# A change to a kernel

A Trainium2 kernel in Tile for eight cores. Each change is traced through the code before it is run; then its result is given, and at the end why.

## The inputs

From the reference program:

~~~python
D_MODEL = 1024
BATCH = 1
SEQ = 1024
DEPTH = 1
MEM_LEN = 256
HG_HEADS = 4
HG_DK = 128
HG_DV = 128
HG_WIDTH = HG_HEADS * HG_DV
HG_CHUNK = 64
SG_GROUPS = 4
SG_DIM = 128
SG_WIDTH = SG_GROUPS * SG_DIM
SG_CHUNK = 128
MIX_WIDTH = HG_WIDTH + SG_WIDTH
IN_WIDTH = 4 * HG_WIDTH + 2 * SG_WIDTH
X_HEADS = 4
X_HEAD_DIM = D_MODEL // X_HEADS
D_FF = 2816
ALPHA = (2.0 * DEPTH) ** 0.25
BETA = (8.0 * DEPTH) ** -0.25
LN_EPS = 1e-5
kernel_name = "hybrid_hgrn2_sgu_macaron_deepnorm"
_drawn_inputs = setup_float32
def setup_float32(seed: int = 0) -> dict:
    key = jax.random.key(0)
    ks = iter(jax.random.split(key, 48))
    L = DEPTH
    def nrm(shape, scale):
        return jax.random.normal(next(ks), shape, jnp.float32) * scale
    def gain(shape):
        return 1.0 + nrm(shape, 0.05)
    def bias(shape):
        return nrm(shape, 0.01)
    d_in = D_MODEL ** -0.5
    f_in = D_FF ** -0.5
    return {
        "x": nrm((BATCH, SEQ, D_MODEL), 1.0),
        "mem": nrm((BATCH, MEM_LEN, D_MODEL), 1.0),
        "ffn1_w_gate": nrm((L, D_MODEL, D_FF), d_in),
        "ffn1_w_up": nrm((L, D_MODEL, D_FF), d_in),
        "ffn1_w_down": nrm((L, D_FF, D_MODEL), f_in * BETA),
        "ln1_g": gain((L, D_MODEL)),
        "ln1_b": bias((L, D_MODEL)),
        "w_in": nrm((L, D_MODEL, IN_WIDTH), d_in),
        "hg_lb_logits": nrm((DEPTH + 1, HG_HEADS, HG_DK), 0.5),
        "hg_norm_g": gain((L, HG_DV)),
        "sg_ln_g": gain((L, SG_GROUPS, SG_DIM)),
        "sg_ln_b": bias((L, SG_GROUPS, SG_DIM)),
        "sg_w_s": nrm((L, SG_GROUPS, SG_CHUNK, SG_CHUNK), SG_CHUNK ** -0.5),
        "sg_b_s": gain((L, SG_GROUPS, SG_CHUNK)),
        "w_out": nrm((L, MIX_WIDTH, D_MODEL), (MIX_WIDTH ** -0.5) * BETA),
        "ln2_g": gain((L, D_MODEL)),
        "ln2_b": bias((L, D_MODEL)),
        "mem_ln_g": gain((L, D_MODEL)),
        "mem_ln_b": bias((L, D_MODEL)),
        "xa_w_q": nrm((L, D_MODEL, D_MODEL), d_in),
        "xa_w_k": nrm((L, D_MODEL, D_MODEL), d_in),
        "xa_w_v": nrm((L, D_MODEL, D_MODEL), d_in * BETA),
        "xa_w_o": nrm((L, D_MODEL, D_MODEL), d_in * BETA),
        "ln3_g": gain((L, D_MODEL)),
        "ln3_b": bias((L, D_MODEL)),
        "ffn2_w_gate": nrm((L, D_MODEL, D_FF), d_in),
        "ffn2_w_up": nrm((L, D_MODEL, D_FF), d_in),
        "ffn2_w_down": nrm((L, D_FF, D_MODEL), f_in * BETA),
        "ln4_g": gain((L, D_MODEL)),
        "ln4_b": bias((L, D_MODEL)),
    }
def setup_float32(seed=0):
    import zlib
    import numpy as np
    out = dict(_drawn_inputs(seed))
    spreads = {}
    factors = {'ln1_b': 4.805,
     'hg_norm_g': 5.016,
     'sg_ln_g': 7.085,
     'sg_ln_b': 30.206,
     'sg_b_s': 5.238,
     'ln2_b': 5.637,
     'mem_ln_g': 8.0,
     'mem_ln_b': 41.0,
     'ln3_b': 5.657,
     'ln4_b': 5.86}
    for name, (base, spread) in spreads.items():
        noise = np.random.default_rng([zlib.crc32(name.encode()), seed]).standard_normal(out[name].shape)
        drawn = base * np.exp(spread * noise) if base else spread * noise
        out[name] = __import__('jax').numpy.asarray(drawn.astype(out[name].dtype))
    for name, factor in factors.items():
        out[name] = (out[name] * factor).astype(out[name].dtype)
    return out
def setup_inputs():
    return {k: jnp.asarray(v).astype(jnp.bfloat16) for k, v in setup_float32(0).items()}
~~~

## The kernel

This version passes the check below. Parts that the changes do not touch are left out, as marked.

~~~python
import numpy as np
from concourse import bass, mybir
from concourse.libnrt import PhysicalAddress, get_dma_mask_from_physical, logical_to_physical_core_id
F32 = mybir.dt.float32
BF16 = mybir.dt.bfloat16
U16 = mybir.dt.uint16
AF = mybir.ActivationFunctionType
OP = mybir.AluOpType
AX = mybir.AxisListType
P = 128
KB = 8
KORD = (4, 5, 6, 0, 7, 1, 2, 3)
D = 1024
ALPHA = 2.0 ** 0.25
EPS = 1e-5
EPS_R = EPS / (ALPHA * ALPHA)
BIG = 1e34
def input_shard_spec():
    tok2 = ("core_a", "core_b")
    all8 = ("core_a", "core_b", "hbm")
    return {
        "x": (None, tok2, None),
        "ffn1_w_gate": (None, None, "hbm"),
        "ffn1_w_up": (None, None, "hbm"),
        "ffn1_w_down": (None, "hbm", None),
        "ffn2_w_gate": (None, None, "hbm"),
        "ffn2_w_up": (None, None, "hbm"),
        "ffn2_w_down": (None, "hbm", None),
        "xa_w_k": (None, None, all8),
        "xa_w_v": (None, None, all8),
    }
def kernel(tc, ins, outs):
    nc = tc.nc
    V, A, T, G, S = nc.vector, nc.scalar, nc.tensor, nc.gpsimd, nc.sync
    out = outs[0]
    before = np.zeros((8 * P, 8), np.float32)
# ... lines 37 to 40 left out
    with ExitStack() as st:
        cst = st.enter_context(tc.tile_pool(name="cst", bufs=1))
        wp = st.enter_context(tc.tile_pool(name="wp", bufs=10))
        act = st.enter_context(tc.tile_pool(name="act", bufs=1))
        rot = st.enter_context(tc.tile_pool(name="rot", bufs=2))
        pmm = st.enter_context(tc.tile_pool(name="pmm", bufs=4, space=bass.MemoryType.PSUM))
        py = st.enter_context(tc.tile_pool(name="py", bufs=1, space=bass.MemoryType.PSUM))
        ptr = st.enter_context(tc.tile_pool(name="ptr", bufs=2, space=bass.MemoryType.PSUM))
        def mm_bank(shape, dt=F32):
            return pmm.tile(shape, dt, tag="mm", name="mm")
        def tr_bank(shape):
            return ptr.tile(shape, BF16, tag="tr", name="tr")
        def ybank():
            return [py.tile([P, 512], F32, tag=f"y{h}", name=f"y{h}") for h in range(2)]
        COLS = ((0, 512), (512, 896), (896, 1024))
        def ypieces(y, z):
            return [y[0][:], y[1][:, 0:384], z[:, 0:P]]
        fz = cst.tile([P, 512], BF16, name="fz")
        V.memset(fz[:], 0.0)
        def fill(n):
            ps = mm_bank([P, 512])
            for i in range(n):
                m = T.matmul(ps[:], lhsT=fz[:, 0:P], rhs=fz[:], start=True, stop=True)
                if i == 0:
                    tc.keep_in_program_order(m)
        part_mine = act.tile([P, D], BF16, name="part_mine")
        part_recv = act.tile([P, D], BF16, name="part_recv")
        kv_mine = act.tile([P, 512], BF16, name="kv_mine")
        kv_all = act.tile([P, 8, 512], BF16, name="kv_all")
        be_mine = act.tile([P, 4], F32, name="be_mine")
        be_all = act.tile([P, 8, 4], F32, name="be_all")
        st_mine = act.tile([P, 2, 256], BF16, name="st_mine")
        st_all = [act.tile([P, 8, 256], BF16, name=f"st_all{i}") for i in range(2)]
        o_mine = act.tile([P, D], BF16, name="o_mine")
        o_all = act.tile([P, 7, D], BF16, name="o_all")
        cc = st.enter_context(tc.collective(
            replica_groups=[list(range(8))],
            shared_outs=[part_recv[:], kv_all[:], be_all[:], st_all[0][:], st_all[1][:], o_all[:]], sems=15))
        s_part, s_kv, s_be, s_st0, s_st1, s_h3, s_part2, *s_o = cc.sems
        region = [None]
        def order(*engines):
            if region[0] is not None:
                region[0].__exit__(None, None, None)
            region[0] = tc.manual_schedule(engines=set(engines)) if engines else None
            if engines:
                region[0].__enter__()
        PE, ACT, DVE, POOL = (mybir.EngineType.PE, mybir.EngineType.Activation, mybir.EngineType.DVE,
                              mybir.EngineType.Pool)
        order(PE)
        xin = [act.tile([P, D], BF16, tag="tmp", bufs=8, name="xin") for _ in range(2)]
        for b in range(2):
            S.dma_start(out=xin[b][:], in_=ins["x"][0, b * P:(b + 1) * P, :])
        pid_a = A.partition_id()
        pid_v = V.partition_id()
        issued, depth = [], 3
        def load(out, in_):
            d = S.dma_start(out=out, in_=in_)
            if len(issued) >= depth:
                tc.add_manual_dep(d.ins, issued[-depth].ins.name, mybir.DependencyInfo(
                    mybir.DependencyClass.Sync, mybir.DependencyReason.DATA), reason="pace")
            issued.append(d)
        def wtile():
            return wp.tile([P, 4096], BF16, tag="w", name="w")
        wg, wu, wd = ins["ffn1_w_gate"], ins["ffn1_w_up"], ins["ffn1_w_down"]
        f1_gu = []
        for p in range(6):
# ... lines 107 to 114 left out
            if p == 1:
                memt = act.tile([P, 2, D], BF16, tag="m6", name="memt")
                load(out=memt[:], in_=ins["mem"][0].rearrange("(b p) d -> p b d", p=P))
        def load_rows(w, r0, nb):
            t = wtile()
            tv = t[:].rearrange("p (b n) -> p b n", b=4)
            for b0 in range(0, nb, 2):
                b1 = min(b0 + 2, nb)
                load(out=tv[:, b0:b1, :],
                     in_=w[r0 + b0 * P:r0 + b1 * P, :].rearrange("(b p) n -> p b n", p=P))
            return tv
        def load_cols(w, c0, n):
            t = wtile()
            tv = t[:].rearrange("p (k n) -> p k n", k=KB)
            for k0 in (0, 4):
                load(out=tv[:, k0:k0 + 4, 0:n],
                     in_=w[k0 * P:(k0 + 4) * P, c0:c0 + n].rearrange("(k p) n -> p k n", p=P))
            return tv
# ... lines 133 to 135 left out
        for j, nm in enumerate(("xa_w_k", "xa_w_v")):
            load(out=wkvv[:, j], in_=ins[nm][0].rearrange("(k p) n -> p k n", p=P))
        sgw = act.tile([P, 4, P], BF16, name="sgw")
        load(out=sgw[:], in_=ins["sg_w_s"][0].rearrange("g t s -> t g s"))
        w_in = ins["w_in"][0]
        w_f = load_cols(w_in, 512, 512)
        w_iv = load_cols(w_in, 1024, 512)
# ... lines 143 to 146 left out
        w_g = load_cols(w_in, 1536, 512)
        w_o = [load_rows(ins["w_out"][0], b * 512, 4) for b in range(2)]
        w_xq = [load_cols(ins["xa_w_q"][0], b * 512, 512) for b in range(2)]
        depth = 3
        w_xo = [load_rows(ins["xa_w_o"][0], b * 512, 4) for b in range(2)]
        f2 = []
        for i in range(3):
            nb = 4 if i < 2 else 3
            f2.append((load_cols(ins["ffn2_w_gate"][0], i * 512, nb * P),
                       load_cols(ins["ffn2_w_up"][0], i * 512, nb * P)))
        f2_d = [load_rows(ins["ffn2_w_down"][0], b * P, min(4, 11 - b)) for b in (0, 4, 8)]
        ident = cst.tile([P, P], BF16, name="ident")
        G.memset(ident[:], 0.0)
        G.affine_select(out=ident[:], in_=ident[:], compare_op=OP.not_equal, fill=1.0, base=0,
                        pattern=[[-1, P]], channel_multiplier=1)
        tri = cst.tile([P, P], BF16, name="tri")
        G.memset(tri[:], 1.0)
        G.affine_select(out=tri[:], in_=tri[:], compare_op=OP.is_ge, fill=0.0, base=0,
                        pattern=[[1, P]], channel_multiplier=-1)
        ones = cst.tile([P, P], BF16, name="ones")
        G.memset(ones[:], 1.0)
        epsr = cst.tile([P, 2], F32, name="epsr")
        G.memset(epsr[:], EPS_R)
        mhalf = cst.tile([P, 4], F32, name="mhalf")
        G.memset(mhalf[:], -0.5)
        segc = cst.tile([P, 4, 8], F32, name="segc")
        G.memset(segc[:], 1.0)
        G.memset(segc[:, :, 0:1], 0.0)
        segm = cst.tile([P, 4, P], BF16, name="segm")
        G.memset(segm[:], 1.0)
        G.memset(segm[:, :, 0:1], 0.0)
        rows = cst.tile([P, P], BF16, name="rows")
        G.memset(rows[:], 0.0)
        names = [("ln1_g", 8), ("ln1_b", 8), ("ln2_g", 8), ("ln2_b", 8), ("ln3_g", 8), ("ln3_b", 8),
                 ("mem_ln_g", 8), ("mem_ln_b", 8), ("hg_lb_logits", 8), ("sg_ln_g", 4), ("sg_ln_b", 4), ("hg_norm_g", 1)]
        col = {}
        r = 0
        for nm, n in names:
            ap = ins[nm]
            if nm == "hg_lb_logits":
                src = ap.rearrange("a h d -> (a h) d")
            elif nm in ("sg_ln_g", "sg_ln_b"):
                src = ap[0]
            elif nm == "hg_norm_g":
                src = ap[0:1, :]
            else:
                src = ap[0].rearrange("(k p) -> k p", p=P)
            G.dma_start(out=rows[r:r + n, :], in_=src)
            col[nm] = r
            r += n
        bsb = act.tile([P, 4, P], BF16, name="bsb")
        G.dma_start(out=bsb[:].rearrange("p g c -> p (g c)"),
                    in_=ins["sg_b_s"][0].rearrange("g c -> (g c)").unsqueeze(0).to_broadcast([P, 512]))
        ln4r = cst.tile([1, 2, D], BF16, name="ln4r")
        G.dma_start(out=ln4r[:, 0, :], in_=ins["ln4_g"][0:1, :])
        G.dma_start(out=ln4r[:, 1, :], in_=ins["ln4_b"][0:1, :])
        ln4 = cst.tile([P, 2, D], BF16, name="ln4")
        pid_g = G.partition_id()
        bef = cst.tile([P, 8], F32, name="bef")
        G.dma_start(out=bef[:], in_=before_t[bass.ds(pid_g * P, P), :])
        xT = act.tile([P, KB, 256], BF16, tag="x4", name="xT")
        off_a = (pid_a % 2, 1 - pid_a % 2)
        off_v = (pid_v % 2, 1 - pid_v % 2)
        fill(6)
        for b in range(2):
            for hf in range(2):
                tp = tr_bank([P, 4, P])
                for k in range(4):
                    T.transpose(tp[:, k, :], xin[b][:, (hf * 4 + k) * P:(hf * 4 + k + 1) * P], ident[:])
                if hf == 0:
                    V.tensor_copy(out=xT[:, 0:4, bass.ds(off_v[1 - b] * P, P)], in_=tp[:])
                else:
                    A.copy(out=xT[:, 4:8, bass.ds(off_a[1 - b] * P, P)], in_=tp[:])
            fill(2)
        def ln_stats(y, eps, between=None):
            stt = rot.tile([P, 3, 6], F32, tag="bst", name="bst")
            for i, t in enumerate(y):
                V.bn_stats(out=stt[:, i, :], in_=t)
            mv = rot.tile([P, 2], F32, tag="mv", name="mv")
            V.bn_aggr(out=mv[:], in_=stt[:, 0:len(y), :].rearrange("p a b -> p (a b)"))
            rs = rot.tile([P, 2], F32, tag="rs", name="rs")
            V.tensor_scalar(out=mv[:, 1:2], in0=mv[:, 1:2], scalar1=eps, scalar2=None, op0=OP.add)
            G.tensor_tensor(out=rs[:, 0:1], in0=mv[:, 1:2], in1=mhalf[:, 0:1], op=OP.pow)
            if between is not None:
                between()
            V.tensor_scalar(out=rs[:, 1:2], in0=mv[:, 0:1], scalar1=rs[:, 0:1], scalar2=-1.0,
                            op0=OP.mult, op1=OP.mult)
            return mv, rs
        def ln_norm(y, mv, rs):
            n = rot.tile([P, D], BF16, tag="nrm", bufs=3, name="nrm")
            c = 512
            for t in y[1:]:
                w = t.shape[-1]
                V.tensor_scalar(out=n[:, c:c + w], in0=t, scalar1=mv[:, 0:1], scalar2=rs[:, 0:1],
                                op0=OP.subtract, op1=OP.mult)
                c += w
            A.activation(out=n[:, 0:512], in_=y[0], func=AF.Identity, scale=rs[:, 0:1], bias=rs[:, 1:2])
            return n
        def ln_out(n, gn, bn, dst, c0=0, dve=True):
            for hf in (1, 0):
                tp = tr_bank([P, 4, P])
# ... lines 248 to 258 left out
        def ln_T(y, eps, gn, bn, dst, which):
            n = ln_norm(y, *ln_stats(y, eps))
            fill(6)
            bc = []
            for hf in range(2):
                ps = mm_bank([P, 512])
                m = T.matmul(ps[:], lhsT=ones[0:1, :], rhs=ln4r[:, which, hf * 512:hf * 512 + 512], start=True, stop=True)
                tc.keep_in_program_order(m)
                bc.append(ps)
            ln_out(n, gn, bn, dst)
            for hf in range(2):
                A.copy(out=ln4[:, which, hf * 512:hf * 512 + 512], in_=bc[hf][:])
        hT = act.tile([P, 11, 256], BF16, tag="h7", name="hT")
        h1T = act.tile([P, KB, P], BF16, tag="hres", bufs=2, name="h1T")
        mT = act.tile([P, KB, 256], BF16, name="mT")
        mem_n = []
        for p in range(6):
            if p == 2:
                order(PE, ACT, DVE)
                prm = cst.tile([P, P], F32, name="prm")
                tp = tr_bank([P, 4, P])
                T.transpose(tp[:, 0, :], rows[:], ident[:])
                V.tensor_copy(out=prm[:], in_=tp[:, 0, :])
                def pc(nm, i):
                    return prm[:, col[nm] + i:col[nm] + i + 1]
            if p in (2, 3):
                my = [memt[:, p - 2, 0:512], memt[:, p - 2, 512:1024]]
                mem_n.append(ln_norm(my, *ln_stats(my, EPS)))
            if p in (3, 4):
                ln_out(mem_n[p - 3], "mem_ln_g", "mem_ln_b", mT, (p - 3) * P)
            nb = 2 if p < 5 else 1
            gp = mm_bank([P, 2, 256])
            up = mm_bank([P, 2, 256])
            for dst, j in ((gp, 0), (up, 1)):
                for b in range(nb):
                    for k in range(KB):
                        T.matmul(dst[:, b, :], lhsT=f1_gu[p][:, j, k, b * P:(b + 1) * P], rhs=xT[:, k, :],
                                 start=(k == 0), stop=(k == KB - 1))
            sg = rot.tile([P, 2, 256], F32, tag="sg", name="sg")
            A.activation(out=sg[:, 0:nb], in_=gp[:, 0:nb], func=AF.Silu)
            V.scalar_tensor_tensor(out=hT[:, 2 * p:2 * p + nb, :], in0=sg[:, 0:nb], scalar=0.5 / ALPHA,
                                   in1=up[:, 0:nb], op0=OP.mult, op1=OP.mult)
        kt = act.tile([P, 4, 4, P], BF16, tag="m6", name="kt")
        sc = act.tile([P, 4, P], BF16, name="sc")
        G.memset(kt[:], 0.0)
        G.memset(sc[:], 0.0)
        lb = cst.tile([P, 3, 4], F32, name="lb")
        lo = col["hg_lb_logits"]
        V.tensor_tensor(out=lb[:, 1, :], in0=prm[:, lo + 4:lo + 8], in1=prm[:, lo:lo + 4], op=OP.subtract)
        A.activation(out=lb[:, 2, :], in_=lb[:, 1, :], func=AF.Exp)
        V.tensor_scalar(out=lb[:, 2, :], in0=lb[:, 2, :], scalar1=1.0, scalar2=None, op0=OP.add)
        V.reciprocal(out=lb[:, 0, :], in_=lb[:, 2, :])
        V.tensor_scalar(out=lb[:, 1, :], in0=lb[:, 0, :], scalar1=-1.0, scalar2=1.0, op0=OP.mult, op1=OP.add)
        V.tensor_scalar(out=lb[:, 2, :], in0=lb[:, 1, :], scalar1=-1.0, scalar2=None, op0=OP.mult)
        sgl = act.tile([P, 4], F32, name="sgl")
        V.tensor_scalar(out=sgl[:], in0=prm[:, col["sg_ln_g"]:col["sg_ln_g"] + 4], scalar1=1.0 / ALPHA, scalar2=None,
                        op0=OP.mult)
        def ffn1_down(dst, hf, c0, first, last):
            for b in range(11):
                T.matmul(dst[:], lhsT=hT[:, b, c0:c0 + P], rhs=f1_d[b // 4][:, b % 4, hf * 512:hf * 512 + 512],
                         start=(first and b == 0), stop=(last and b == 10), skip_group_check=True)
        for hf in range(2):
            yp = mm_bank([P, 512])
            ffn1_down(yp, hf, 0, True, True)
            if hf == 0:
                A.copy(out=part_mine[:, 0:512], in_=yp[:])
            else:
                V.tensor_copy(out=part_mine[:, 512:1024], in_=yp[:])
        def to_partner(dst, src, sem):
            for arm in tc.SwitchCoreId([POOL], n=128):
                me = arm.pa.phys
                pa = PhysicalAddress.from_phys(me ^ 1)
                cc.remote_dma(dst, src, remote_sem=sem, pid=pa.pnc, routing_id=pa.rid,
                              dma_engine_mask=get_dma_mask_from_physical(me, me ^ 1))
            cc.wait_inc(sem, 16, acquire=[dst])
        to_partner(part_recv[:], part_mine[:], s_part)
        def residual(dst, c0, c1, src, t0):
            for kk in range(c0 // P, c1 // P):
                T.matmul(dst[:, kk * P - c0:(kk + 1) * P - c0], lhsT=src[:, kk, t0:t0 + P], rhs=ident[:],
                         start=(kk == c0 // P), stop=False, skip_group_check=True)
        def own(dst, c0, c1):
            for b in range(11):
                T.matmul(dst, lhsT=hT[:, b, P:2 * P], rhs=f1_d[b // 4][:, b % 4, c0:c1],
                         start=False, stop=False, skip_group_check=True)
        def add_part(dst, c0, c1):
            T.matmul(dst, lhsT=ident[:], rhs=part_recv[:, c0:c1], start=False, stop=True, skip_group_check=True)
        z = mm_bank([P, 512])
        y = ypieces(ybank(), z)
        for i in range(3):
# ... lines 348 to 354 left out
        wT = act.tile([P, 4, P], BF16, name="wT")
        tp = tr_bank([P, 4, P])
        for g in range(4):
            T.transpose(tp[:, g, :], sgw[:, g, :], ident[:])
        mv1, rs1 = ln_stats(y, EPS_R, lambda: V.tensor_tensor(
            out=wT[:], in0=tp[:], in1=tri[:].unsqueeze(1).to_broadcast([P, 4, P]), op=OP.mult))
# ... lines 361 to 369 left out
        A.copy(out=kv_mine[:], in_=kvp[:])
        def proj_T_h(ps, w, src, heads):
            for h in heads:
                for k in KORD:
                    T.matmul(ps[:, h, :], lhsT=w[:, k, h * P:(h + 1) * P], rhs=src[:, k, :],
                             start=(k == KORD[0]), stop=(k == KORD[-1]))
        def proj_T(w, src):
            ps = mm_bank([P, 4, P])
            proj_T_h(ps, w, src, range(4))
            return ps
        def proj_arriving(blocks, src):
            yb = ybank()
            started = set()
            for k in KORD:
                for first, dst, w in blocks:
                    T.matmul(dst, lhsT=w(k), rhs=src[:, k, :], start=(first and k == KORD[0]), stop=(k == KORD[-1]),
                             skip_group_check=True)
                for i, (c0, c1) in enumerate(COLS[0:2]):
                    if c0 <= k * P < c1:
                        T.matmul(yb[i][:, k * P - c0:(k + 1) * P - c0], lhsT=src[:, k, :], rhs=ident[:],
                                 start=(i not in started), stop=False, skip_group_check=True)
                        started.add(i)
            return yb
        def out_part(dst, c0, c1, w, src, kks, last):
            for kk in kks:
                T.matmul(dst, lhsT=src[:, kk, :], rhs=w[kk // 4][:, kk % 4, c0:c1],
                         start=False, stop=(last and kk == kks[-1]), skip_group_check=True)
        def out_last(yb, w, src, kks, done):
            z = mm_bank([P, 512])
            y = ypieces(yb, z)
            for i in range(2):
                out_part(y[i], *COLS[i], w, src, kks, True)
            residual(y[2], *COLS[2], done, 0)
            out_part(y[2], *COLS[2], w, src, range(KB), True)
            return y
        def proj_tok(w, src):
            ps = mm_bank([P, 512])
            for k in range(KB):
                T.matmul(ps[:], lhsT=src[:, k, :], rhs=w[:, k, :], start=(k == 0), stop=(k == KB - 1))
            return ps
        order(PE, ACT, DVE, POOL)
        sig = act.tile([P, 4, P], F32, tag="tmp", bufs=8, name="sig")
        lf = act.tile([P, 4, P], F32, tag="tmp", bufs=8, name="lf")
        kk_ = act.tile([P, 4, P], F32, name="kk_")
        bcs = act.tile([P, 4, P], F32, name="bcs")
        iv = act.tile([P, 512], BF16, name="iv")
        dke = act.tile([P, 4, P], F32, tag="tmp", bufs=8, name="dke")
        kdT = act.tile([P, 4, P], BF16, name="kdT")
        bm_ = act.tile([P, 4, 4, 32], F32, tag="tmp", bufs=8, name="bm_")
        es = [act.tile([P, 4, P], F32, tag="ke", bufs=4, name="ke") for _ in range(4)]
        eb = act.tile([P, 4, P], F32, tag="tmp", bufs=8, name="eb")
        qh = act.tile([P, 4, P], BF16, name="qh")
        qt = act.tile([P, 4, P], BF16, name="qt")
        kd = act.tile([P, 4, P], BF16, name="kd")
        vg = act.tile([P, 4, P], F32, tag="tmp", bufs=8, name="vg")
        uT = act.tile([P, 4, P], F32, tag="tmp", bufs=8, name="uT")
        rp = mm_bank([P, 4, P])
        T.matmul(rp[:].rearrange("p g t -> p (g t)"), lhsT=ones[:], rhs=wT[:].rearrange("p g t -> p (g t)"),
                 start=True, stop=True)
        fp = mm_bank([P, 4, P])
        yb = proj_arriving([(h == 0, fp[:, h, :], lambda k, h=h: w_f[:, k, h * P:(h + 1) * P]) for h in range(4)], h1T)
        sgb = act.tile([P, 4, P], F32, name="sgb")
        for g in range(4):
            V.scalar_tensor_tensor(out=sgb[:, g, :], in0=rp[:, g, :], scalar=pc("sg_ln_b", g), in1=bsb[:, g, :],
                                   op0=OP.mult, op1=OP.add)
        ivp = proj_tok(w_iv, h1T)
        qp = proj_T(w_q, h1T)
        A.activation(out=sig[:], in_=fp[:], func=AF.Tanh, scale=0.5)
        V.tensor_scalar(out=sig[:], in0=sig[:], scalar1=0.5, scalar2=0.5, op0=OP.mult, op1=OP.add)
        for hh in range(2):
            hs = slice(2 * hh, 2 * hh + 2)
            for h in (2 * hh, 2 * hh + 1):
                V.tensor_scalar(out=lf[:, h, :], in0=sig[:, h, :], scalar1=lb[:, 1, h:h + 1], scalar2=lb[:, 0, h:h + 1],
                                op0=OP.mult, op1=OP.add)
            A.activation(out=lf[:, hs, :], in_=lf[:, hs, :], func=AF.Ln)
        for hh in range(2):
            hs = slice(2 * hh, 2 * hh + 2)
            V.tensor_tensor_scan(out=bcs[:, hs, :].rearrange("p h t -> p (h t)"),
                                 data0=segm[:, hs, :].rearrange("p h t -> p (h t)"),
                                 data1=lf[:, hs, :].rearrange("p h t -> p (h t)"), initial=0.0, op0=OP.mult, op1=OP.add)
        for h in range(4):
            G.tensor_scalar(out=kk_[:, h, :], in0=sig[:, h, :], scalar1=lb[:, 2, h:h + 1], scalar2=lb[:, 1, h:h + 1],
                            op0=OP.mult, op1=OP.add)
        V.tensor_copy(out=be_mine[:], in_=bcs[:, :, P - 1])
        inc = cc.remote_dma_broadcast_einops(be_all[:], be_mine[:], remote_sem=s_be, repeat="R p f -> S p R f")
# ... lines 455 to 457 left out
        def ke_sub(E, i):
            n = 32 * (i + 1)
            E.tensor_tensor(out=es[i][:, :, 0:n], in0=bcs[:, :, 0:n], in1=mid[:, :, i:i + 1].to_broadcast([P, 4, n]),
                            op=OP.subtract)
        def ke_exp(i):
            n = 32 * (i + 1)
            A.activation(out=es[i][:, :, 0:n], in_=es[i][:, :, 0:n], func=AF.Exp, scale=-1.0)
        def ke_mul(i):
            n = 32 * (i + 1)
            V.scalar_tensor_tensor(out=kt[:, i, :, 0:n], in0=es[i][:, :, 0:n], scalar=BIG, in1=kk_[:, :, 0:n],
                                   op0=OP.min, op1=OP.mult)
        ke_sub(V, 3)
        ke_sub(V, 2)
        G.tensor_tensor(out=bm_[:], in0=b4, in1=mid.unsqueeze(3).to_broadcast([P, 4, 4, 32]), op=OP.subtract)
        ke_sub(G, 1)
        ke_sub(G, 0)
        for hh in range(2):
            hs = slice(2 * hh, 2 * hh + 2)
            for h in (2 * hh, 2 * hh + 1):
                A.activation(out=dke[:, h, :], in_=bcs[:, h, :], func=AF.Exp, scale=-1.0, bias=bcs[:, h, P - 1:P])
            V.tensor_tensor(out=kdT[:, hs, :], in0=dke[:, hs, :], in1=kk_[:, hs, :], op=OP.mult)
        A.copy(out=iv[:], in_=ivp[:])
        vp = mm_bank([P, 512])
        for k0 in (0, 4):
# ... lines 482 to 485 left out
            for h in (k0 // 2, k0 // 2 + 1):
                T.transpose(tp[:, h % 2, :], kdT[:, h, :], ident[:])
            V.tensor_copy(out=kd[:, hs, :], in_=tp[:])
        uu = mm_bank([P, 4, P])
        proj_T_h(uu, w_u, h1T, (0,))
        upp = mm_bank([P, 4, P])
        for h in range(4):
            T.matmul(upp[:, h, :], lhsT=kd[:, h, :], rhs=iv[:, h * P:(h + 1) * P], start=True, stop=True)
        A.activation(out=bm_[:], in_=bm_[:], func=AF.Exp)
        A.activation(out=eb[:], in_=bcs[:], func=AF.Exp)
        for i, sem in enumerate((s_st0, s_st1)):
            A.copy(out=st_mine[:, i, :], in_=upp[:, 2 * i:2 * i + 2, :].rearrange("p h d -> p (h d)"))
            inc = cc.remote_dma_broadcast_einops(st_all[i][:], st_mine[:, i, :], remote_sem=sem, repeat="R p f -> S p R f")
# ... lines 499 to 501 left out
        proj_T_h(uu, w_u, h1T, (1,))
        gp = proj_tok(w_g, h1T)
        for i in (3, 2, 1, 0):
            ke_exp(i)
        V.scalar_tensor_tensor(out=qt[:], in0=bm_[:].rearrange("p h i t -> p h (i t)"), scalar=BIG, in1=qp[:],
                               op0=OP.min, op1=OP.mult)
        bmk = act.tile([P, 4, 8], F32, name="bmk")
        pre = act.tile([P, 4, 8], F32, name="pre")
        wgt = act.tile([P, 4, 8], F32, name="wgt")
        V.tensor_tensor(out=bmk[:], in0=be_all[:].rearrange("p c h -> p h c"),
                        in1=bef[:].unsqueeze(1).to_broadcast([P, 4, 8]), op=OP.mult)
        V.tensor_tensor_scan(out=pre[:].rearrange("p h c -> p (h c)"), data0=segc[:].rearrange("p h c -> p (h c)"),
                             data1=bmk[:].rearrange("p h c -> p (h c)"), initial=0.0, op0=OP.mult, op1=OP.add)
        V.tensor_tensor(out=pre[:], in0=pre[:, :, 7:8].to_broadcast([P, 4, 8]), in1=pre[:], op=OP.subtract)
        A.activation(out=wgt[:], in_=pre[:], func=AF.Exp)
        V.tensor_tensor(out=qh[:], in0=eb[:], in1=qp[:], op=OP.mult)
        for i in (3, 2, 1, 0):
            ke_mul(i)
        V.tensor_tensor(out=wgt[:], in0=wgt[:], in1=bef[:].unsqueeze(1).to_broadcast([P, 4, 8]), op=OP.mult)
        scp = mm_bank([P, 4, P])
        for h in range(4):
            for i in range(4):
                T.matmul(scp[:, h, 32 * i:32 * i + 32], lhsT=kt[:, i, h, :], rhs=qt[:, h, 32 * i:32 * i + 32],
                         start=True, stop=True)
        proj_T_h(uu, w_u, h1T, (2, 3))
        gt = act.tile([P, 512], F32, tag="tmp", bufs=8, name="gt")
        gs_ = act.tile([P, 4, P], F32, tag="tmp", bufs=8, name="gs_")
        ub = act.tile([P, 4, P], F32, tag="tmp", bufs=8, name="ub")
        ug = act.tile([P, 4, P], F32, tag="tmp", bufs=8, name="ug")
        sq = act.tile([P, 4, P], F32, tag="tmp", bufs=8, name="sq")
        vst = act.tile([P, 4, 6], F32, name="vst")
        vmv = act.tile([P, 4, 2], F32, name="vmv")
        vrs = act.tile([P, 4], F32, name="vrs")
        vn = act.tile([P, 4, P], BF16, name="vn")
        us = act.tile([P, 7, 4, P], BF16, tag="h7", name="us")
        ss = act.tile([P, 4], F32, name="ss")
        rr = act.tile([P, 4], F32, name="rr")
        oa = act.tile([P, 4, P], BF16, name="oa")
        mixT = act.tile([P, 8, P], BF16, name="mixT")
        A.activation(out=vg[:], in_=vp[:].rearrange("p (g c) -> p g c", g=4), func=AF.Gelu_apprx_tanh)
        A.activation(out=gt[:], in_=gp[:], func=AF.Tanh, scale=0.5)
        A.activation(out=uT[:], in_=uu[:], func=AF.Gelu_apprx_tanh)
        V.copy_predicated(out=sc[:], mask=tri[:].bitcast(U16).unsqueeze(1).to_broadcast([P, 4, P]), data=scp[:])
        for g in range(4):
            V.bn_stats(out=vst[:, g, :], in_=vg[:, g, :])
        for g in range(4):
            V.bn_aggr(out=vmv[:, g, :], in_=vst[:, g, :])
        V.tensor_scalar(out=vrs[:], in0=vmv[:, :, 1], scalar1=EPS, scalar2=None, op0=OP.add)
        G.tensor_tensor(out=vrs[:], in0=vrs[:], in1=mhalf[:], op=OP.pow)
        ops = [mm_bank([P, 2, P]) for _ in range(2)]
        for h in range(4):
            T.matmul(ops[h // 2][:, h % 2, :], lhsT=sc[:, h, :], rhs=iv[:, h * P:(h + 1) * P], start=(h % 2 == 0),
                     stop=False, skip_group_check=True)
        def scaled_states(pr_, engines):
            for n, e in enumerate(engines):
                c, h = n // 2, 2 * pr_ + n % 2
                src, w = st_all[pr_][:, c, (n % 2) * P:(n % 2 + 1) * P], wgt[:, h, c:c + 1]
                if e == "A":
                    A.activation(out=us[:, c, h, :], in_=src, func=AF.Copy, scale=w)
                else:
                    (G if e == "G" else V).tensor_scalar(out=us[:, c, h, :], in0=src, scalar1=w, scalar2=None, op0=OP.mult)
        def add_states(pr_):
            for c in range(7):
                for h in (2 * pr_, 2 * pr_ + 1):
                    T.matmul(ops[pr_][:, h % 2, :], lhsT=qh[:, h, :], rhs=us[:, c, h, :], start=False, stop=(c == 6),
                             skip_group_check=True)
        def squares(pr_):
            for h in (2 * pr_, 2 * pr_ + 1):
                A.activation(out=sq[:, h, :], in_=ops[pr_][:, h % 2, :], func=AF.Square, accum_out=ss[:, h:h + 1])
        def rms(pr_):
            hs = slice(2 * pr_, 2 * pr_ + 2)
            V.tensor_scalar(out=rr[:, hs], in0=ss[:, hs], scalar1=1.0 / P, scalar2=EPS, op0=OP.mult, op1=OP.add)
            G.tensor_tensor(out=rr[:, hs], in0=rr[:, hs], in1=mhalf[:, hs], op=OP.pow)
        def gate(pr_):
            for h in (2 * pr_, 2 * pr_ + 1):
                V.scalar_tensor_tensor(out=oa[:, h, :], in0=ops[pr_][:, h % 2, :], scalar=rr[:, h:h + 1],
                                       in1=gs_[:, h, :], op0=OP.mult, op1=OP.mult)
        def to_mix(pr_):
            tp = tr_bank([P, 2, P])
            for h in (2 * pr_, 2 * pr_ + 1):
                T.transpose(tp[:, h % 2, :], oa[:, h, :], ident[:])
            V.tensor_scalar(out=mixT[:, 2 * pr_:2 * pr_ + 2, :], in0=tp[:], scalar1=pc("hg_norm_g", 0),
                            scalar2=0.5 / ALPHA, op0=OP.mult, op1=OP.mult)
        fill(4)
        scaled_states(0, "VAVVAVAVVAVAVA")
        add_states(0)
        fill(2)
        for g in range(4):
            G.tensor_scalar(out=vn[:, g, :], in0=vg[:, g, :], scalar1=vmv[:, g, 0:1], scalar2=vrs[:, g:g + 1],
                            op0=OP.subtract, op1=OP.mult)
        G.tensor_tensor(out=ub[:], in0=uT[:], in1=sgb[:], op=OP.mult)
        for g in range(4):
            A.activation(out=ug[:, g, :], in_=uT[:, g, :], func=AF.Copy, scale=sgl[:, g:g + 1])
        scaled_states(1, "VVAVVVAVVVAVVA")
        V.scalar_tensor_tensor(out=gs_[:].rearrange("p h d -> p (h d)"), in0=gt[:], scalar=1.0, in1=gp[:],
                               op0=OP.add, op1=OP.mult)
        add_states(1)
        sp = mm_bank([P, 4, P])
        for g in range(4):
            T.matmul(sp[:, g, :], lhsT=vn[:, g, :], rhs=wT[:, g, :], start=True, stop=True)
        squares(0)
        squares(1)
        rms(0)
        V.tensor_tensor(out=ug[:], in0=sp[:], in1=ug[:], op=OP.mult)
        rms(1)
        V.scalar_tensor_tensor(out=mixT[:, 4:8, :], in0=ub[:], scalar=1.0 / ALPHA, in1=ug[:], op0=OP.mult, op1=OP.add)
        fill(3)
        A.activation(out=epsr[:, 1:2], in_=epsr[:, 0:1], func=AF.Exp)
        y0, y1 = yb[0][:], yb[1][:, 0:384]
        gate(0)
        out_part(y0, *COLS[0], w_o, mixT, (4, 5, 6, 7), False)
        to_mix(0)
        gate(1)
        out_part(y1, *COLS[1], w_o, mixT, (4, 5, 6, 7), False)
        to_mix(1)
        out_part(y0, *COLS[0], w_o, mixT, (0, 1), False)
        out_part(y1, *COLS[1], w_o, mixT, (0, 1), False)
        y = out_last(yb, w_o, mixT, (2, 3), h1T)
        h2T = act.tile([P, KB, P], BF16, tag="hres", bufs=2, name="h2T")
        ln_T(y, EPS_R, "ln2_g", "ln2_b", h2T, 0)
        order(PE, ACT, DVE)
        qT = act.tile([P, 8, P], BF16, tag="tmp", bufs=8, name="qT")
        mx = act.tile([P, 4], F32, name="mx")
        sm = act.tile([P, 4], F32, name="sm")
        pr = act.tile([P, 4, 256], BF16, tag="tmp", bufs=8, name="pr")
        pn = act.tile([P, 4, 256], BF16, tag="tmp", bufs=8, name="pn")
        pT = act.tile([P, 4, 2, P], BF16, tag="tmp", bufs=8, name="pT")
        oT = act.tile([P, 8, P], BF16, tag="tmp", bufs=8, name="oT")
        def q_head(h):
            ps = mm_bank([P, 2, P])
            for e in range(2):
                j = 2 * (h % 2) + e
                for k in KORD:
                    T.matmul(ps[:, e, :], lhsT=w_xq[h // 2][:, k, j * P:(j + 1) * P], rhs=h2T[:, k, :],
                             start=(k == KORD[0]), stop=(k == KORD[-1]))
            A.activation(out=qT[:, 2 * h:2 * h + 2, :], in_=ps[:], func=AF.Copy, scale=1.0 / 16)
        def score(h):
            ps = mm_bank([P, 256])
            for e in range(2):
                T.matmul(ps[:], lhsT=qT[:, 2 * h + e, :], rhs=kv_all[:, 2 * h + e, 0:256], start=(e == 0), stop=(e == 1))
            V.tensor_reduce(out=mx[:, h:h + 1], in_=ps[:], axis=AX.X, op=OP.max, negate=True)
            return ps
        def soft(h, ps):
            A.activation(out=pr[:, h, :], in_=ps[:], func=AF.Exp, bias=mx[:, h:h + 1], accum_out=sm[:, h:h + 1])
        def norm(h):
            V.reciprocal(out=sm[:, h:h + 1], in_=sm[:, h:h + 1])
            V.tensor_scalar(out=pn[:, h, :], in0=pr[:, h, :], scalar1=sm[:, h:h + 1], scalar2=1.0 / ALPHA,
                            op0=OP.mult, op1=OP.mult)
        def p_trans(h):
            tp = tr_bank([P, 2, P])
            for mb in range(2):
                T.transpose(tp[:, mb, :], pn[:, h, mb * P:(mb + 1) * P], ident[:])
            V.tensor_copy(out=pT[:, h], in_=tp[:])
        def pv(h):
            ps = mm_bank([P, 2, P])
            for e in range(2):
                for mb in range(2):
                    T.matmul(ps[:, e, :], lhsT=kv_all[:, 2 * h + e, 256 + mb * P:256 + (mb + 1) * P],
                             rhs=pT[:, h, mb, :], start=(mb == 0), stop=(mb == 1))
            A.copy(out=oT[:, 2 * h:2 * h + 2, :], in_=ps[:])
# ... lines 662 to 691 left out
        h3T = act.tile([P, KB, P], BF16, tag="hres", bufs=2, name="h3T")
# ... lines 693 to 696 left out
        h2f = act.tile([P, 11, 256], BF16, tag="h7", name="h2f")
        def gate_up(i, src, c0):
# ... lines 699 to 709 left out
            sg = rot.tile([P, 4, P], F32, tag="sg", name="sg")
# ... lines 711 to 714 left out
        def down(dst, c0, c1, t0, first):
            for b in range(11):
                T.matmul(dst, lhsT=h2f[:, b, t0:t0 + P], rhs=f2_d[b // 4][:, b % 4, c0:c1],
                         start=(first and b == 0), stop=(first and b == 10), skip_group_check=True)
# ... lines 719 to 730 left out
        A.activation(out=epsr[:, 1:2], in_=epsr[:, 0:1], func=AF.Sqrt)
# ... lines 732 to 739 left out
        stt = rot.tile([P, 3, 6], F32, tag="bst", name="bst")
        for i in range(3):
            V.bn_stats(out=stt[:, i, :], in_=y[i])
        mv = rot.tile([P, 2], F32, tag="mv", name="mv")
        V.bn_aggr(out=mv[:], in_=stt[:].rearrange("p a b -> p (a b)"))
        rs = rot.tile([P, 2], F32, tag="rs", name="rs")
        A.activation(out=rs[:, 0:1], in_=mv[:, 1:2], func=AF.Sqrt, bias=epsr[:, 0:1])
        of = act.tile([P, D], F32, tag="x4", name="of")
        def centre(c0, c1):
            for i, (p0, p1) in enumerate(COLS):
                a, b = max(c0, p0), min(c1, p1)
                if a < b:
                    V.scalar_tensor_tensor(out=of[:, a:b], in0=y[i][:, a - p0:b - p0], scalar=mv[:, 0:1],
                                           in1=ln4[:, 0, a:b], op0=OP.subtract, op1=OP.mult)
        def scale(c0, c1):
            V.scalar_tensor_tensor(out=o_mine[:, c0:c1], in0=of[:, c0:c1], scalar=rs[:, 1:2], in1=ln4[:, 1, c0:c1],
                                   op0=OP.mult, op1=OP.add)
        centre(0, 256)
        V.reciprocal(out=rs[:, 1:2], in_=rs[:, 0:1])
# ... lines 759 to 768 left out
            def phys(r):
                return logical_to_physical_core_id(arm.logical - rank + r, arm.node_id_4)
# ... lines 771 to 791 left out
~~~

## The check

Each version is built for the chip and then run in the instruction-level simulator with its race detector on. The run must end, and the outputs must be finite and agree with the reference within bounds. A version can fail by a data race, a semaphore race, a deadlock, NaN or inf, wrong values, a read of memory that it has not written, or a refusal by the build. The simulator fills memory that was never written with NaN and refuses most reads of bytes that still belong to an earlier tile. Tile gives a tile its slot at its first write; tiles of one tag take their slots in the order in which the code first writes them, while other ready work may be reordered; a deadlock over slots is found when the kernel is built.

## Change 1, to the kernel above

~~~diff
--- before.py
+++ after.py
@@ -178,15 +178,13 @@
         rows = cst.tile([P, P], BF16, name="rows")
         G.memset(rows[:], 0.0)
         names = [("ln1_g", 8), ("ln1_b", 8), ("ln2_g", 8), ("ln2_b", 8), ("ln3_g", 8), ("ln3_b", 8),
-                 ("mem_ln_g", 8), ("mem_ln_b", 8), ("hg_lb_logits", 8), ("sg_ln_g", 4), ("sg_ln_b", 4), ("hg_norm_g", 1)]
+                 ("mem_ln_g", 8), ("mem_ln_b", 8), ("hg_lb_logits", 8), ("hg_norm_g", 1)]
         col = {}
         r = 0
         for nm, n in names:
             ap = ins[nm]
             if nm == "hg_lb_logits":
                 src = ap.rearrange("a h d -> (a h) d")
-            elif nm in ("sg_ln_g", "sg_ln_b"):
-                src = ap[0]
             elif nm == "hg_norm_g":
                 src = ap[0:1, :]
             else:
@@ -194,9 +192,11 @@
             G.dma_start(out=rows[r:r + n, :], in_=src)
             col[nm] = r
             r += n
-        bsb = act.tile([P, 4, P], BF16, name="bsb")
-        G.dma_start(out=bsb[:].rearrange("p g c -> p (g c)"),
-                    in_=ins["sg_b_s"][0].rearrange("g c -> (g c)").unsqueeze(0).to_broadcast([P, 512]))
+        sgr = act.tile([P, 2, 512], BF16, name="sgr")
+        for i, nm in enumerate(("sg_ln_g", "sg_ln_b")):
+            G.dma_start(out=sgr[:, i, :], in_=ins[nm][0].rearrange("g c -> (g c)").unsqueeze(0).to_broadcast([P, 512]))
+        bsr = act.tile([1, 512], BF16, name="bsr")
+        G.dma_start(out=bsr[:], in_=ins["sg_b_s"][0].rearrange("g c -> (g c)").unsqueeze(0))
         ln4r = cst.tile([1, 2, D], BF16, name="ln4r")
         G.dma_start(out=ln4r[:, 0, :], in_=ins["ln4_g"][0:1, :])
         G.dma_start(out=ln4r[:, 1, :], in_=ins["ln4_b"][0:1, :])
@@ -310,9 +310,6 @@
         V.reciprocal(out=lb[:, 0, :], in_=lb[:, 2, :])
         V.tensor_scalar(out=lb[:, 1, :], in0=lb[:, 0, :], scalar1=-1.0, scalar2=1.0, op0=OP.mult, op1=OP.add)
         V.tensor_scalar(out=lb[:, 2, :], in0=lb[:, 1, :], scalar1=-1.0, scalar2=None, op0=OP.mult)
-        sgl = act.tile([P, 4], F32, name="sgl")
-        V.tensor_scalar(out=sgl[:], in0=prm[:, col["sg_ln_g"]:col["sg_ln_g"] + 4], scalar1=1.0 / ALPHA, scalar2=None,
-                        op0=OP.mult)
         def ffn1_down(dst, hf, c0, first, last):
             for b in range(11):
                 T.matmul(dst[:], lhsT=hT[:, b, c0:c0 + P], rhs=f1_d[b // 4][:, b % 4, hf * 512:hf * 512 + 512],
@@ -423,15 +420,8 @@
         kd = act.tile([P, 4, P], BF16, name="kd")
         vg = act.tile([P, 4, P], F32, tag="tmp", bufs=8, name="vg")
         uT = act.tile([P, 4, P], F32, tag="tmp", bufs=8, name="uT")
-        rp = mm_bank([P, 4, P])
-        T.matmul(rp[:].rearrange("p g t -> p (g t)"), lhsT=ones[:], rhs=wT[:].rearrange("p g t -> p (g t)"),
-                 start=True, stop=True)
         fp = mm_bank([P, 4, P])
         yb = proj_arriving([(h == 0, fp[:, h, :], lambda k, h=h: w_f[:, k, h * P:(h + 1) * P]) for h in range(4)], h1T)
-        sgb = act.tile([P, 4, P], F32, name="sgb")
-        for g in range(4):
-            V.scalar_tensor_tensor(out=sgb[:, g, :], in0=rp[:, g, :], scalar=pc("sg_ln_b", g), in1=bsb[:, g, :],
-                                   op0=OP.mult, op1=OP.add)
         ivp = proj_tok(w_iv, h1T)
         qp = proj_T(w_q, h1T)
         A.activation(out=sig[:], in_=fp[:], func=AF.Tanh, scale=0.5)
@@ -526,13 +516,12 @@
         proj_T_h(uu, w_u, h1T, (2, 3))
         gt = act.tile([P, 512], F32, tag="tmp", bufs=8, name="gt")
         gs_ = act.tile([P, 4, P], F32, tag="tmp", bufs=8, name="gs_")
-        ub = act.tile([P, 4, P], F32, tag="tmp", bufs=8, name="ub")
-        ug = act.tile([P, 4, P], F32, tag="tmp", bufs=8, name="ug")
         sq = act.tile([P, 4, P], F32, tag="tmp", bufs=8, name="sq")
         vst = act.tile([P, 4, 6], F32, name="vst")
         vmv = act.tile([P, 4, 2], F32, name="vmv")
         vrs = act.tile([P, 4], F32, name="vrs")
         vn = act.tile([P, 4, P], BF16, name="vn")
+        wTs = sgw
         us = act.tile([P, 7, 4, P], BF16, tag="h7", name="us")
         ss = act.tile([P, 4], F32, name="ss")
         rr = act.tile([P, 4], F32, name="rr")
@@ -582,30 +571,33 @@
                 T.transpose(tp[:, h % 2, :], oa[:, h, :], ident[:])
             V.tensor_scalar(out=mixT[:, 2 * pr_:2 * pr_ + 2, :], in0=tp[:], scalar1=pc("hg_norm_g", 0),
                             scalar2=0.5 / ALPHA, op0=OP.mult, op1=OP.mult)
-        fill(4)
+        sp = mm_bank([P, 4, P])
+        T.matmul(sp[:].rearrange("p g t -> p (g t)"), lhsT=ones[0:1, :], rhs=bsr[:], start=True, stop=False,
+                 skip_group_check=True)
+        for g in range(4):
+            T.matmul(sp[:, g, :], lhsT=sgr[:, 1, g * P:(g + 1) * P], rhs=wT[:, g, :], start=False, stop=False,
+                     skip_group_check=True)
+        fill(2)
         scaled_states(0, "VAVVAVAVVAVAVA")
         add_states(0)
+        for g in range(4):
+            V.tensor_scalar(out=wTs[:, g, :], in0=wT[:, g, :], scalar1=vrs[:, g:g + 1], scalar2=None, op0=OP.mult)
+        for g in range(4):
+            V.scalar_tensor_tensor(out=vn[:, g, :], in0=vg[:, g, :], scalar=vmv[:, g, 0:1],
+                                   in1=sgr[:, 0, g * P:(g + 1) * P], op0=OP.subtract, op1=OP.mult)
         fill(2)
         for g in range(4):
-            G.tensor_scalar(out=vn[:, g, :], in0=vg[:, g, :], scalar1=vmv[:, g, 0:1], scalar2=vrs[:, g:g + 1],
-                            op0=OP.subtract, op1=OP.mult)
-        G.tensor_tensor(out=ub[:], in0=uT[:], in1=sgb[:], op=OP.mult)
-        for g in range(4):
-            A.activation(out=ug[:, g, :], in_=uT[:, g, :], func=AF.Copy, scale=sgl[:, g:g + 1])
-        scaled_states(1, "VVAVVVAVVVAVVA")
-        V.scalar_tensor_tensor(out=gs_[:].rearrange("p h d -> p (h d)"), in0=gt[:], scalar=1.0, in1=gp[:],
-                               op0=OP.add, op1=OP.mult)
+            T.matmul(sp[:, g, :], lhsT=vn[:, g, :], rhs=wTs[:, g, :], start=False, stop=True, skip_group_check=True)
+        scaled_states(1, "AVAGAVAAVGAVAV")
         add_states(1)
-        sp = mm_bank([P, 4, P])
-        for g in range(4):
-            T.matmul(sp[:, g, :], lhsT=vn[:, g, :], rhs=wT[:, g, :], start=True, stop=True)
         squares(0)
         squares(1)
         rms(0)
-        V.tensor_tensor(out=ug[:], in0=sp[:], in1=ug[:], op=OP.mult)
+        V.scalar_tensor_tensor(out=mixT[:, 4:8, :], in0=sp[:], scalar=1.0 / ALPHA, in1=uT[:], op0=OP.mult, op1=OP.mult)
+        V.scalar_tensor_tensor(out=gs_[:].rearrange("p h d -> p (h d)"), in0=gt[:], scalar=1.0, in1=gp[:],
+                               op0=OP.add, op1=OP.mult)
         rms(1)
-        V.scalar_tensor_tensor(out=mixT[:, 4:8, :], in0=ub[:], scalar=1.0 / ALPHA, in1=ug[:], op0=OP.mult, op1=OP.add)
-        fill(3)
+        fill(2)
         A.activation(out=epsr[:, 1:2], in_=epsr[:, 0:1], func=AF.Exp)
         y0, y1 = yb[0][:], yb[1][:, 0:384]
         gate(0)
~~~

### Trace

1. Hunks in diff order.
 - `names` loses `sg_ln_g` and `sg_ln_b`, and their `src` branch goes. This touches `rows`, `col` and `prm` indices.
 - `bsb` [P,4,P] is replaced by `sgr` [P,2,512] (two broadcast DMAs) and `bsr` [1,512] (one DMA).
 - `sgl` and its DVE op are removed.
 - `rp` (an "mm" bank), its matmul, `sgb` and its four DVE ops are removed.
 - `ub` and `ug` (tag "tmp") are removed. `wTs = sgw` is an alias.
 - `sp` moves from after `add_states(1)` to before `add_states(0)`, with five new matmuls. `fill(4)` becomes `fill(2)`.
 - After `add_states(0)`, DVE writes `wTs` and `vn`. The Pool `vn` and `ub` ops and the ACT `ug` ops go. Four matmuls close `sp`, and `scaled_states(1, ...)` has a new engine string.
 - The `gs_` DVE op moves from before `add_states(1)` to after the new `mixT[:, 4:8, :]` op, which reads `sp`. `fill(3)` becomes `fill(2)`.

2. Row table. The old total is 8×8 + 8 + 4 + 4 + 1 = 81, counting `hg_lb_logits` with the eights. The new total is 73, within the 128 rows of `rows`. `col` is recomputed by the loop, so `hg_norm_g` sits at 72 and `pc("hg_norm_g", 0)` follows it. The only printed uses of the dropped names were `sgl` and `sgb`, both removed. The unused rows still come from `G.memset(rows[:], 0.0)`.

3. New loads. `sgr[:, i, :]` is 512 elements on 128 partitions from a flattened (4,128) row, and both halves are written. `bsr[:]` is [1,512] from 512 elements. All three are plain bf16 copies. In SBUF, `bsb` (1024 B), `sgb` (2048 B) and `sgl` leave, while `sgr` (2048 B) and `bsr` (1024 B) arrive, so the total does not grow.

4. Is the algebra of `sp` the same? Partition c, column (g,t) gets `ones[0:1, :]` × `bsr`, which is b_s[g,t]. Next comes Σ_s b[g,c]·wT[s,g,t], then Σ_s (vg−mean)·gain[c] · wT·rstd[s]. The rstd moved from `vn` to `wTs`, where it is per partition s, so the product is unchanged. Multiplying by `uT`/ALPHA matches the old `ub`/ALPHA plus `sp`·`ug`. Values agree up to rounding.

5. PSUM flags on `sp`. The first matmul has `start=True` over all 512 columns of the bank. The following ones use `start=False` and add. As the Trainium skill's PSUM page states, a first matmul with the clear flag resets the bank's bits, and no other group starts in that bank. The accumulation is intact, provided nothing else shares the bank.

6. Does `wTs = sgw` overwrite live data? The last printed read of `sgw` is `T.transpose(tp[:, g, :], sgw[:, g, :], ident[:])`, whose result went to `wT` long before. Tile orders the write after that read. The shape is [P,4,P] bf16 and every g is written before the closing matmuls. `vrs` is read on DVE after the Pool `pow`, as a tracked dependency.

7. Operand legality. The `mixT[:, 4:8, :]` op has one PSUM tensor input (`sp`) and one SBUF input (`uT`). The `vn` op has SBUF inputs starting at partition 0. The "G" entries in `scaled_states(1, "AVAGAVAAVGAVAV")` read `st_all`, `wgt` and write `us`, all SBUF. The string has 14 letters, for c = 0..6 and two heads.

8. "tmp" slots (8). Two uses fewer, and `sq` is now first written before `gs_`. In write order: `sig, lf, dke, bm_, eb, vg, uT, gt, sq, gs_`, following the two `xin`. `sq` is ninth and needs one release among these. `sig`, `lf`, `dke`, `bm_` and `eb` have all had their last readers by then, in `kk_`, `bcs`, `kdT`, `qt` and `qh`. No wait here points forward.

9. "mm" slots: `pmm` has `bufs=4`. Following first writes in this region: `fp`, `ivp`, `qp`, `vp` fill four. `uu` takes the slot of `fp` (read by `sig`'s Tanh). `upp` takes that of `ivp` (read by `A.copy(out=iv[:], ...)`). `gp` takes that of `upp` (read by the `st_mine` copies). `scp` takes that of `qp`, whose last reader is the `qh` op. At that point `vp`, `uu`, `gp` and `scp` hold the four slots.

10. Next are `ops[0]` and `ops[1]`. The slots come from `vp` (read by the `vg` Gelu), `uu` (read by the `uT` Gelu) and `scp` (read by `V.copy_predicated`). These three readers stand before the `ops` matmuls in the code. After `ops`, the holders are `gp`, `ops[0]` and `ops[1]`, with one slot free.

11. In the version before, the fourth slot served `fill(4)`, then `fill(2)`. A fill bank has no reader, so it frees after its own matmuls. `sp` came after the `gs_` op in code, and `gs_` frees `gp`. Four slots sufficed.

12. In the new version, `sp`'s first write, the `ones[0:1, :]` matmul, takes the fourth slot. The holders are then `gp`, `ops[0]`, `ops[1]`, `sp`. After the four `sgr` matmuls into `sp`, the next PE code is `fill(2)`, whose `mm_bank([P, 512])` is a fifth tile. Which of the four can free a slot for it?

13. Releases, each followed to its last reader.
 - `sp` is read by the `mixT[:, 4:8, :]` op, after the closing matmuls `lhsT=vn[:, g, :]`, which follow this fill on PE.
 - `ops[0]` is last read in `gate(0)`, after `squares(0)` and `add_states(0)`, also past this fill on PE.
 - `ops[1]` is last read in `gate(1)`, later still.
 - `gp` is read by `gt`'s Tanh, which precedes, and by the `gs_` op (`in1=gp[:]`).

14. Can `gs_` run early? By data it needs only `gt` and `gp`. But the region is `order(PE, ACT, DVE, POOL)`, a `tc.manual_schedule` over those engines, so DVE keeps its code order. `gs_` stands behind the `mixT[:, 4:8, :]` op, which waits for `sp`'s closing matmuls. DVE also meets `V.tensor_scalar(out=rr[:, hs], ...)` of `rms(0)` first, needing `ss` from `squares(0)`, needing `add_states(0)`.

15. Can PE step past the fill? The region names PE, and `fill` also calls `tc.keep_in_program_order(m)` on its first matmul. So `add_states(0)` and the closing `sp` matmuls stay behind it. The cycle: fill matmul → slot of `gp` → `gs_` on DVE → `mixT[:, 4:8, :]` → closing `sp` matmuls on PE → fill matmul. No timing breaks it. The left-out lines 482–485 and 499–501 come before `gp` and cannot free these four tiles.

16. Remaining places. The second `fill(2)` after `add_states(0)` meets the same full pool. The last `fill(2)`, after `gs_`, would find slots. Removing `rp` only lowers demand earlier.

17. Weighing: arithmetic, flags, operands, SBUF space and the alias hold up. The one fault is the "mm" pool, with five tiles needed from four slots and every release behind the waiting matmul. It is independent of schedule and met while the build assigns slots, before any value is computed. The forecast is a deadlock over slots at the first `fill(2)` after `sp`'s opening matmuls.

Verdict before the run: it deadlocks (chance of passing: 4 in 100).

### Result

The version deadlocked.

~~~text
concourse.bass_interp.DeadlockException: Deadlock detected!
Tile mm_1160 (needed by I-1161, InstMatmult from kernel.py::63) is waiting for a slot of tag 'mm' (without tag= or offset=, a tile's tag is its name) of pool 'pmm' (bufs=4); all of that tag's slots are held by mm_1062, mm_1148, mm_1149, mm_1154.
Tile w_226 (needed by I-227, InstDMACopy from kernel.py::97) is waiting for a slot of tag 'w' (without tag= or offset=, a tile's tag is its name) of pool 'wp' (bufs=10); all of that tag's slots are held by w_196, w_199, w_202, w_205, w_208, w_211, w_214, w_217, w_220, w_223.
If the tiles on a line above must be live at the same time, raise bufs= for their tag or give some of them another tag.
Core 0, ins I-230, InstDMACopy from kernel.py::97 deadlocked waiting for instruction I-227, InstDMACopy from kernel.py::97 to start in instruction I-230
Core 0, ins I-231, InstDMACopy from kernel.py::97 deadlocked waiting for instruction I-227, InstDMACopy from kernel.py::97 to complete in instruction I-231
Core 0, ins I-239, InstDMACopy from kernel.py::97 deadlocked waiting for instruction I-236, InstDMACopy from kernels/tile_own_c3
~~~

## Trying a fix

Steps 12 to 15 found this. `mm_1160`, needed by I-1161, is the first `fill(2)` after the opening of `sp`; the holders `mm_1062`, `mm_1148`, `mm_1149`, `mm_1154` are `gp`, `ops[0]`, `ops[1]`, `sp`. The `w_226` line likely only follows. The cut message ends at I-239.

~~~diff
--- before.py
+++ after.py
@@ -578,4 +578,6 @@
             T.matmul(sp[:, g, :], lhsT=sgr[:, 1, g * P:(g + 1) * P], rhs=wT[:, g, :], start=False, stop=False,
                      skip_group_check=True)
+        V.scalar_tensor_tensor(out=gs_[:].rearrange("p h d -> p (h d)"), in0=gt[:], scalar=1.0, in1=gp[:],
+                               op0=OP.add, op1=OP.mult)
         fill(2)
         scaled_states(0, "VAVVAVAVVAVAVA")
@@ -595,6 +597,4 @@
         rms(0)
         V.scalar_tensor_tensor(out=mixT[:, 4:8, :], in0=sp[:], scalar=1.0 / ALPHA, in1=uT[:], op0=OP.mult, op1=OP.mult)
-        V.scalar_tensor_tensor(out=gs_[:].rearrange("p h d -> p (h d)"), in0=gt[:], scalar=1.0, in1=gp[:],
-                               op0=OP.add, op1=OP.mult)
         rms(1)
         fill(2)
~~~

The `gs_` op now stands on DVE before anything that needs later PE work, so `gp` frees a bank and each fill finds a fourth slot beside `ops[0]`, `ops[1]` and `sp`. In "tmp", `gs_` is ninth and `sq` tenth; `sig` and `lf` have had their last readers. SBUF does not grow. The remaining risk is a fault that the deadlock hid, in the `sgw` alias, the Pool entries or the values, which looks small. Chance of passing: 90 in 100.

The patched version passed the check.

The run confirms that the slots suffice once `gs_` stands ahead of the first of these fills; the patched version was not run on a chip. The patch cures the fault. It gives up only the change's late place for `gs_`, which DVE now runs before `scaled_states(0, ...)`. The second `fill(2)` is mended by the same move, not tested alone. "`gs_` is ninth and `sq` tenth" leaves out the two `xin`. The `w_226` reading stays unproven.

## Why change 1 failed

The message shows a tile that waits for a slot of its tag, and the four tiles that hold them. The code shows why no slot comes free: each release needs work that stands behind the waiting matmul in the fixed order of PE. Before the change, `sp` was first written after `add_states(1)`, with the `gs_` op ahead of it in the code. The fills before that used the fourth slot of "mm", and `sp` found room. The change took away both protections at once.

On a chip. The build stops while the instructions are being ordered, so no program exists and nothing reaches a chip.

The trace in hindsight. Steps 12 to 15 decided it. Step 16 stands by the code: in the failing version the second `fill(2)` would meet the same four holders, and the last one follows `gs_`, which frees `gp`. Step 8 is false in its write order `sig, lf, dke, bm_, eb, vg, uT, gt, sq, gs_`: the code first writes `bm_` (on Pool) before `dke`, and `gt` before `uT`. `sq` is still ninth after the two `xin`, and the releases that the step names still cover it. The four holders in the message bear out the slot count of steps 9 to 12. The values in step 4 are borne out by the patched version, which keeps that algebra.

To carry over. When a PSUM accumulation is opened earlier, or the last reader of a bank is moved later, list the live tiles of that tag at each later allocation. Where they fill all the slots, check that at least one release needs nothing that is ordered behind the waiting instruction; filler banks count too.
